# A change to a kernel

A Trainium2 kernel in Tile. Each change is traced through the code before it is run; then its result is given, and at the end why.

## The inputs

From the reference program:

~~~python
D_MODEL = 2048
BATCH = 1
SEQ = 256
DEPTH = 1
ATT_HEADS = 8
ATT_QK_DIM = 128
ATT_V_DIM = 2 * ATT_QK_DIM
ATT_WIDTH = ATT_HEADS * ATT_V_DIM
ATT_Q_WIDTH = ATT_HEADS * 2 * ATT_QK_DIM
Q_BLOCK = 128
SSM_HEADS = 32
SSM_HEAD_DIM = 64
SSM_WIDTH = SSM_HEADS * SSM_HEAD_DIM
SSM_GROUPS = 4
SSM_STATE = 128
SSM_CONV = 4
SSM_CHUNK = 128
SSM_CONV_DIM = SSM_WIDTH + 2 * SSM_GROUPS * SSM_STATE
MIX_WIDTH = ATT_WIDTH + SSM_WIDTH
IN_WIDTH = 2 * ATT_Q_WIDTH + ATT_WIDTH + SSM_WIDTH + SSM_CONV_DIM + SSM_HEADS
D_FF = -(-8 * D_MODEL // (3 * 256)) * 256
RMS_EPS = 1e-6
SUB_EPS = 1e-5
kernel_name = "hymba_diffattn_ssd_hybrid_block"
_first_inputs = setup_inputs
_narrow_inputs = setup_inputs
~~~

The reference program's inputs, by name, type and shape:

~~~text
x: float32 [1, 256, 2048]
norm_mix_w: float32 [1, 2048]
w_in: float32 [1, 2048, 11296]
lambda_q1: float32 [1, 128]
lambda_k1: float32 [1, 128]
lambda_q2: float32 [1, 128]
lambda_k2: float32 [1, 128]
subln_w: float32 [1, 256]
conv_w: float32 [1, 4, 3072]
conv_b: float32 [1, 3072]
dt_bias: float32 [1, 32]
a_log: float32 [1, 32]
d_skip: float32 [1, 32]
ssm_norm_w: float32 [1, 2048]
w_out: float32 [1, 4096, 2048]
norm_ffn_w: float32 [1, 2048]
w_gate: float32 [1, 2048, 5632]
w_up: float32 [1, 2048, 5632]
w_down: float32 [1, 5632, 2048]
norm_final_w: float32 [2048]
~~~

## The kernel

This version passes the check below.

~~~python
import math
from contextlib import ExitStack
import numpy as np
import concourse.bass as bass
import concourse.tile as tile
from concourse import mybir
from concourse._compat import with_exitstack
F32 = mybir.dt.float32
F32R = mybir.dt.float32r
AF = mybir.ActivationFunctionType
ALU = mybir.AluOpType
AX = mybir.AxisListType
PSUM = bass.MemoryType.PSUM
P = 128
D = 2048
T = 256
KT = D // P
AH = 8
SH = 32
SG = 4
NCONV = 24
DFF = 5632
NF = DFF // 512
MIX_ORDER = (4, 5, 6, 0, 1, 2, 7, 3)
LAM0 = 0.8 - 0.6 * math.exp(-0.3 * 0)
QSC = 128.0 ** -0.5
MASKED = -1e37
C_MIX, C_FFN, C_CW, C_CB, C_LAM = 0, 16, 32, 128, 152
NCOLS = 156
R_DTB, R_ALOG, R_DSK, R_SUB, R_SSM, R_FIN = 0, 32, 64, 96, 352, 2400
NROWS = 4448
K_ID, K_U, K_G, K_ND = 0, 128, 256, 384
NCST = 640
@with_exitstack
def block_kernel(ctx: ExitStack, tc: tile.TileContext, wst, xT, xtm, cols, rows, cst, out):
    nc = tc.nc
    V, A, G, PE = nc.vector, nc.scalar, nc.gpsimd, nc.tensor
    base = ctx.enter_context(tc.tile_pool(name="base", bufs=1))
    psp = ctx.enter_context(tc.tile_pool(name="psp", bufs=4, space=PSUM))
    def pst():
        return psp.tile([P, 512], F32, tag="ps", name="ps")
    def pmm():
        return psp.tile([P, 512], F32, tag="mm", name="pm")
    def pad(pool, n):
        pool.tile([P, n], F32, name="pad")
    def f32(ap):
        return ap.bitcast(F32)
    def mul(o, a, b):
        V.tensor_tensor(o, a, b, op=ALU.mult)
    def add(o, a, b):
        V.tensor_tensor(o, a, b, op=ALU.add)
    def stt(o, a, s, b, op0, op1):
        V.scalar_tensor_tensor(out=o, in0=a, scalar=s, in1=b, op0=op0, op1=op1)
    def bc_in(ap, n):
        return ap.unsqueeze(2).to_broadcast([ap.shape[0], ap.shape[1], n])
    def bc_out(ap, n):
        return ap.unsqueeze(1).to_broadcast([ap.shape[0], n, ap.shape[1]])
    colt = base.tile([P, NCOLS], F32, name="colt")
    cs = base.tile([P, NCST], F32, name="cs")
    rowt = base.tile([P, R_SSM], F32, name="rowt")
    nhalf = base.tile([P, 2], F32, name="nhalf")
    ones = base.tile([P, P], F32, name="ones")
    A.dma_start(colt, cols)
    G.memset(nhalf, -0.5)
    G.memset(ones, 1.0)
    ident = cs[:, K_ID:K_ID + P]
    U = cs[:, K_U:K_U + P]
    nd = cs[:, K_ND:K_ND + 2 * P]
    def rsqrt(o, ssq, n, eps):
        w = ssq.shape[1]
        G.tensor_scalar(out=o, in0=ssq, scalar1=1.0 / n, scalar2=eps, op0=ALU.mult, op1=ALU.add)
        G.tensor_tensor(out=o, in0=o, in1=nhalf[:, 0:w], op=ALU.pow)
    NCHUNK = wst.shape[0]
    raws, parts, loaded, ready = {}, {}, set(), set()
    def w_dma(i, pieces=1):
        if i >= NCHUNK or i in loaded:
            return
        loaded.add(i)
        raw = base.tile([P, 2048], F32, tag="raw", name="raw", bufs=3)
        raws[i] = raw
        n = 2048 // pieces
        for j in range(pieces):
            nc.sync.dma_start(raw[:, j * n:(j + 1) * n], wst[i, :, j * n:(j + 1) * n])
    def w_split(i):
        if i >= NCHUNK or i in ready:
            return
        ready.add(i)
        raw = raws.pop(i)
        got = []
        for hf in range(2):
            r = raw[:, hf * 1024:(hf + 1) * 1024]
            hi = base.tile([P, 1024], F32R, tag="whi", name="whi", bufs=4)
            lo = base.tile([P, 1024], F32R, tag="wlo", name="wlo", bufs=4)
            A.copy(hi, r)
            V.tensor_tensor(lo, r, f32(hi), op=ALU.subtract)
            got.append((hi, lo))
        parts[i] = got
    class Side:
        def __init__(self):
            self.tasks, self.ran = [], -1
        def later(self, cost, fn, wait=0):
            self.tasks.append((cost, fn, Stream.i + wait if wait else None))
        def drain(self, budget):
            while self.tasks and budget > 0:
                cost, fn, came = self.tasks[0]
                if came is not None and (Stream.i < came or Stream.i == self.ran):
                    break
                self.tasks.pop(0)
                fn()
                self.ran = Stream.i
                budget -= cost
            return budget
    ssd, att = Side(), Side()
    def drain(budget):
        ssd.drain(att.drain(budget))
    def drain_all(q):
        while q.tasks:
            q.ran = -1
            q.tasks = [(c, fn, None) for c, fn, _ in q.tasks]
            q.drain(1e9)
    class Stream:
        i = 0
    def step(mm, budget, post=None):
        i = Stream.i
        w_dma(i)
        w_dma(i + 1)
        w_dma(i + 2)
        w_split(i)
        w_split(i + 1)
        mm(parts.pop(i))
        if post is not None:
            post()
        drain(budget)
        Stream.i += 1
    def mm_feat(pm, hl):
        def run(got):
            for hf in range(2):
                hi, lo = got[hf]
                for k in range(8):
                    kk = hf * 8 + k
                    c = slice(k * P, (k + 1) * P)
                    PE.matmul(pm, hi[:, c], hl[:, kk, :], start=(kk == 0), stop=False)
                    PE.matmul(pm[:, 0:T], lo[:, c], hl[:, kk, 0:T], start=False, stop=(kk == KT - 1))
        return run
    def mm_tok(pms, hl, k0, first, last, toks=(0, 1)):
        def run(got):
            for hf in range(2):
                hi, lo = got[hf]
                for t in toks:
                    for k in range(2):
                        kk = k0 + hf * 2 + k
                        w = slice(k * 512, (k + 1) * 512)
                        xh = hl[:, kk, t * P:(t + 1) * P]
                        xl = hl[:, kk, T + t * P:T + (t + 1) * P]
                        s = first and hf == 0 and k == 0
                        e = last and hf == 1 and k == 1
                        PE.matmul(pms[t], xh, hi[:, w], start=s, stop=False)
                        PE.matmul(pms[t], xh, lo[:, w], start=False, stop=False)
                        PE.matmul(pms[t], xl, hi[:, w], start=False, stop=e)
        return run
    xhl = base.tile([P, KT, 2 * T], F32R, tag="xhl", name="xhl")
    dramp = ctx.enter_context(tc.tile_pool(name="dramp", bufs=1, space=bass.MemoryType.DRAM))
    phase_mix, phase_a, phase_att = ExitStack(), ExitStack(), ExitStack()
    mixp = phase_mix.enter_context(tc.tile_pool(name="mixp", bufs=1, side="right"))
    mixt = mixp.tile([P, 32, T], F32, name="mixt")
    pt = phase_att.enter_context(tc.tile_pool(name="pt", bufs=1))
    pa = phase_a.enter_context(tc.tile_pool(name="pa", bufs=1))
    A.copy(nhalf[:, 1:2], nhalf[:, 0:1])
    warm = psp.tile([P, 512], F32, tag="ps", name="warm")
    for _ in range(9):
        PE.matmul(warm[:, 0:P], ones, ones, start=True, stop=True)
    loaded.add(0)
    raws[0] = base.tile([P, 2048], F32, tag="raw", name="raw", bufs=3)
    xrs = []
    for qd in range(4):
        xr = pt.tile([P, 4, T], F32, tag="v", name="xr", bufs=2)
        xrs.append(xr)
        if qd == 0:
            for k in range(4):
                nc.sync.dma_start(xr[:, k, :], xT[:, k, :])
                nc.sync.dma_start(raws[0][:, k * 512:(k + 1) * 512], wst[0, :, k * 512:(k + 1) * 512])
        else:
            nc.sync.dma_start(xr, xT[:, qd * 4:(qd + 1) * 4, :])
            w_dma(qd, 2)
    nc.sync.dma_start(cs, cst)
    nc.sync.dma_start(rowt, rows[:, 0:R_SSM].to_broadcast([P, R_SSM]))
    def x_split(k):
        xr = xrs[k // 4][:, k % 4, :]
        w = colt[:, C_MIX + k:C_MIX + k + 1]
        A.activation(xhl[:, k, 0:T], xr, AF.Copy, scale=w)
        stt(xhl[:, k, T:2 * T], xr, w, f32(xhl[:, k, 0:T]), ALU.mult, ALU.subtract)
    pm0 = [pmm() for _ in range(4)]
    for qd in range(4):
        got = []
        for j in range(4):
            k = qd * 4 + j
            x_split(k)
            if qd == 0:
                r = raws[0][:, j * 512:(j + 1) * 512]
                hi = base.tile([P, 1024], F32R, tag="whi", name="whi", bufs=4)
                lo = base.tile([P, 1024], F32R, tag="wlo", name="wlo", bufs=4)
                A.copy(hi[:, 0:512], r)
                V.tensor_tensor(lo[:, 0:512], r, f32(hi[:, 0:512]), op=ALU.subtract)
                got.append((hi, lo, 0))
        if qd == 0:
            raws.pop(0)
        else:
            w_split(qd)
            for hi, lo in parts.pop(qd):
                got += [(hi, lo, 0), (hi, lo, 512)]
        for j in range(4):
            k = qd * 4 + j
            hi, lo, o = got[j]
            for c in range(4):
                w = slice(o + c * P, o + (c + 1) * P)
                PE.matmul(pm0[c], hi[:, w], xhl[:, k, :], start=(k == 0), stop=False)
                PE.matmul(pm0[c][:, 0:T], lo[:, w], xhl[:, k, 0:T], start=False, stop=(k == KT - 1))
    Stream.i = 4
    w_dma(4)
    w_dma(5)
    ssq = pt.tile([P, 2, 2], F32, name="ssq")
    def sum_squares():
        for t in range(2):
            for j in range(2):
                xr = pt.tile([P, 1024], F32, tag="v", name="xs", bufs=2)
                nc.sync.dma_start(xr, xtm[t, :, j * 1024:(j + 1) * 1024])
                A.activation(xr, xr, AF.Square, accum_out=ssq[:, t, j:j + 1])
    rstd = pt.tile([P, 2], F32, name="rstd")
    rs0 = pt.tile([P, 2], F32, name="rs0")
    rbc = pt.tile([P, T], F32, name="rbc")
    rbq = pt.tile([P, T], F32, name="rbq")
    def diag_tokens(pool, r, tag="dg", n=P):
        dgs = [pool.tile([P, n], F32, tag=tag, name="dg", bufs=2)[:, 0:P] for _ in range(2)]
        for t in range(2):
            V.tensor_scalar_mul(dgs[t], ident, r[:, t:t + 1])
        return dgs
    def bcast_tokens(dgs, o):
        ps = pst()
        for t in range(2):
            PE.matmul(ps[:, t * P:(t + 1) * P], ones, dgs[t], start=True, stop=True)
        A.copy(o, ps[:, 0:T])
    nlam = pt.tile([P, 1], F32, name="nlam")
    lp = pt.tile([P, 2], F32, name="lp")
    le = pt.tile([P, 2], F32, name="le")
    sub08 = pt.tile([P, T], F32, name="sub08")
    def make_rstd():
        add(rs0, ssq[:, :, 0], ssq[:, :, 1])
        rsqrt(rstd, rs0, D, 1e-6)
        return diag_tokens(pt, rstd)
    def make_scales(dgs):
        bcast_tokens(dgs, rbc)
        V.tensor_scalar_mul(rbq, rbc, QSC)
        mul(lp, colt[:, C_LAM:C_LAM + 2], colt[:, C_LAM + 2:C_LAM + 4])
        ps = pst()
        PE.matmul(ps[:, 0:2], ones, lp, start=True, stop=True)
        A.activation(le, ps[:, 0:2], AF.Exp)
        V.tensor_sub(nlam, le[:, 1:2], le[:, 0:1])
        V.tensor_scalar_add(nlam, nlam, -LAM0)
        V.tensor_scalar_mul(sub08, rowt[:, R_SUB:R_SUB + T], 1.0 - LAM0)
    def evict_sum(pool, pm, o):
        r = pool.tile([P, T], F32, tag="evr", name="evr", bufs=2)
        A.copy(r, pm[:, T:2 * T])
        add(o, pm[:, 0:T], r)
    def evict_feat(pool, pm, o, scale):
        evict_sum(pool, pm, o)
        mul(o, o, scale)
    dt = pa.tile([P, 2, SH], F32, name="dt")
    adt = pa.tile([P, 2, SH], F32, name="adt")
    acs = pa.tile([P, 2, SH], F32, name="acs")
    acd = dramp.tile([SH, T], F32, name="acd")
    dec0 = pa.tile([P, SH], F32, name="dec0")
    ea1 = pa.tile([P, SH], F32, name="ea1")
    def flat(ap):
        return ap.rearrange("p a b -> p (a b)")
    def make_dt(pm):
        dr = pa.tile([P, T], F32, tag="up", name="dr", bufs=2)
        evict_feat(pt, pm, dr, rbc)
        ps = pst()
        for t in range(2):
            PE.transpose(ps[:, t * SH:(t + 1) * SH], dr[0:SH, t * P:(t + 1) * P], ident[0:SH, 0:SH])
        s = [pa.tile([P, 2, SH], F32, tag=f"dts{j}", name=f"dts{j}") for j in range(4)]
        v, e, t2, pl = s
        for t in range(2):
            add(v[:, t, :], ps[:, t * SH:(t + 1) * SH], rowt[:, R_DTB:R_DTB + SH])
        stt(e, v, -1.0, v, ALU.mult, ALU.min)
        A.activation(e, e, AF.Exp)
        V.tensor_scalar_add(t2, e, 2.0)
        V.reciprocal(t2, t2)
        mul(e, e, t2)
        mul(t2, e, e)
        V.tensor_scalar_mul(pl, t2, 1.0 / 15.0)
        for c in (13, 11, 9, 7, 5, 3):
            stt(pl, pl, 1.0 / c, t2, ALU.add, ALU.mult)
        stt(pl, pl, 1.0, e, ALU.add, ALU.mult)
        V.tensor_scalar_max(v, v, 0.0)
        stt(dt, pl, 2.0, v, ALU.mult, ALU.add)
        ae = pa.tile([P, SH], F32, name="ae")
        A.activation(ae, rowt[:, R_ALOG:R_ALOG + SH], AF.Exp)
        stt(adt, dt, -1.0, bc_out(ae, 2), ALU.mult, ALU.mult)
        ps = pst()
        PE.matmul(ps[:, 0:SH], cs[:, K_G:K_G + P], adt[:, 0, :], start=True, stop=True)
        for c in range(2):
            PE.matmul(ps[:, (c + 1) * SH:(c + 2) * SH], U, adt[:, c, :], start=True, stop=True)
        A.activation(dec0, ps[:, 0:SH], AF.Exp)
        A.activation(ea1, ps[:, 2 * SH:3 * SH], AF.Exp)
        V.tensor_copy(flat(acs), ps[:, SH:3 * SH])
        ps = pst()
        for c in range(2):
            PE.transpose(ps[0:SH, c * P:(c + 1) * P], acs[:, c, :], ident)
        act = pa.tile([SH, T], F32, name="act")
        A.copy(act, ps[0:SH, 0:T])
        nc.sync.dma_start(acd, act)
    def conv(pm, j, o):
        up = pa.tile([P, T + 3], F32, tag="up", name="up", bufs=2)
        G.memset(up[:, 0:3], 0.0)
        evict_feat(pt, pm, up[:, 3:T + 3], rbc)
        acc = pa.tile([P, T], F32, tag="acc", name="acc", bufs=2)
        cw = lambda s: colt[:, C_CW + s * NCONV + j:C_CW + s * NCONV + j + 1]
        A.activation(acc, up[:, 0:T], AF.Identity, scale=cw(0), bias=colt[:, C_CB + j:C_CB + j + 1])
        for s in range(1, 4):
            stt(acc, up[:, s:s + T], cw(s), acc, ALU.mult, ALU.add)
        A.activation(o, acc, AF.Silu)
    def ssm_group(g):
        h0 = g * 8
        Bf = pa.tile([P, T], F32, tag="Bf", name="Bf", bufs=2)
        Cf = pa.tile([P, T], F32, tag="Cf", name="Cf", bufs=2)
        Bt = pa.tile([P, P], F32, tag="Bt", name="Bt", bufs=2)
        y = pa.tile([P, 2, 512], F32, tag="y", name="y", bufs=1)
        X = pa.tile([P, 2, 512], F32, tag="X", name="X", bufs=1)
        cbm = pa.tile([P, 2, P], F32, tag="cbm", name="cbm", bufs=1)
        st = pa.tile([P, 512], F32, tag="st", name="st", bufs=1)
        pxs = {}
        def q8(ap):
            return ap.rearrange("p (h q) -> p h q", q=64)
        def bt():
            ps = pst()
            PE.transpose(ps[:, 0:P], Bf[:, 0:P], ident)
            V.tensor_copy(Bt, ps[:, 0:P])
        def cb():
            ps = pst()
            for c in range(2):
                s = slice(c * P, (c + 1) * P)
                PE.matmul(ps[:, s], Bf[:, s], Cf[:, s], start=True, stop=True)
            mul(cbm, ps[:, 0:T].rearrange("p (c l) -> p c l", c=2), bc_out(U, 2))
        def xs_block(b, sil):
            for c in range(2):
                if b == 0:
                    pxs[c] = pst()
                PE.transpose(pxs[c][:, b * P:(b + 1) * P], sil[:, c * P:(c + 1) * P], ident)
        def xs_done():
            for c in range(2):
                mul(q8(X[:, c, :]), q8(pxs[c]), bc_in(dt[:, c, h0:h0 + 8], 64))
                mul(q8(y[:, c, :]), q8(pxs[c]), bc_in(rowt[:, R_DSK + h0:R_DSK + h0 + 8], 64))
        def state():
            Xd = pa.tile([P, 512], F32, tag="Xd", name="Xd", bufs=1)
            mul(q8(Xd), q8(X[:, 0, :]), bc_in(dec0[:, h0:h0 + 8], 64))
            ps = pst()
            PE.matmul(ps, Bt, Xd, start=True, stop=True)
            A.copy(st, ps)
        ys = {}
        def diag(c, hh):
            keep = {}
            def run():
                L = pa.tile([P, 4, P], F32, tag="L", name="L", bufs=2)
                for r in range(4):
                    h = hh * 4 + r
                    V.tensor_scalar(out=L[:, r, :], in0=acr[0][:, h, c * P:(c + 1) * P],
                                    scalar1=acs[:, c, h0 + h:h0 + h + 1], scalar2=0.0,
                                    op0=ALU.subtract, op1=ALU.min)
                A.activation(flat(L), flat(L), AF.Exp)
                mul(L, L, bc_out(cbm[:, c, :], 4))
                keep[0] = L
            def run2():
                if hh == 0:
                    ys[c] = pst()
                for r in range(4):
                    w = slice((hh * 4 + r) * 64, (hh * 4 + r + 1) * 64)
                    PE.matmul(ys[c][:, w], keep[0][:, r, :], X[:, c, w], start=True, stop=True)
            return run, run2
        def y_done(c):
            def run():
                add(y[:, c, :], ys[c], y[:, c, :])
                if c == 1:
                    ps = pst()
                    PE.matmul(ps, Cf[:, P:T], st, start=True, stop=True)
                    yo = pa.tile([P, 512], F32, tag="Xd", name="yo", bufs=1)
                    mul(q8(yo), q8(ps), bc_in(ea1[:, h0:h0 + 8], 64))
                    add(y[:, c, :], y[:, c, :], yo)
            return run
        def gate(t, pz):
            s = pa.tile([P, 512], F32, tag="sz", name="sz", bufs=2)
            A.activation(s, pz, AF.Silu, scale=rstd[:, t:t + 1])
            def run():
                mul(s, y[:, t, :], s)
                q = pa.tile([P, 2], F32, tag="zq", name="zq", bufs=2)
                jk = pst()
                A.activation(jk, s, AF.Square, accum_out=q[:, 0:1])
                rsqrt(q[:, 1:2], q[:, 0:1], 512, 1e-5)
                stt(s, s, q[:, 1:2], wz[0], ALU.mult, ALU.mult)
            def run2():
                ps = pst()
                for b in range(4):
                    PE.transpose(ps[:, b * P:(b + 1) * P], s[:, b * P:(b + 1) * P], ident)
                A.copy(mixt[:, 16 + 4 * g:20 + 4 * g, t * P:(t + 1) * P], ps.rearrange("p (b t) -> p b t", b=4))
            return run, run2
        wz, acr = [], []
        def rows_in():
            wz.append(pa.tile([P, 512], F32, tag="wz", name="wz", bufs=1))
            nc.sync.dma_start(wz[0], rows[:, R_SSM + g * 512:R_SSM + (g + 1) * 512].to_broadcast([P, 512]))
            acr.append(pa.tile([P, 8, T], F32, tag="acr", name="acr", bufs=1))
            row = acd[h0:h0 + 8, :].rearrange("h t -> (h t)").unsqueeze(0).to_broadcast([P, 8 * T])
            nc.sync.dma_start(acr[0], row.rearrange("p (h t) -> p h t", h=8))
        def run_group(budget):
            ssd.later(0, rows_in)
            for what in range(6):
                pm = pmm()
                if what == 0:
                    post = lambda pm=pm: (conv(pm, 16 + g, Bf), ssd.later(0.3, bt, 2))
                elif what == 1:
                    post = lambda pm=pm: (conv(pm, 20 + g, Cf), ssd.later(0.4, cb, 2))
                else:
                    b = what - 2
                    def post(pm=pm, b=b):
                        sil = pa.tile([P, T], F32, tag="sil", name="sil", bufs=3)
                        conv(pm, 4 * g + b, sil)
                        ssd.later(0.1, lambda: xs_block(b, sil), 2)
                step(mm_feat(pm, xhl), budget, post)
            ssd.later(2.4, xs_done, True)
            ssd.later(0.7, state, True)
            tasks = [diag(c, hh) for c in range(2) for hh in range(2)]
            for j in range(4):
                ssd.later(1.4, tasks[j][0], j == 0)
                if j > 0:
                    ssd.later(0.1, tasks[j - 1][1], True)
                if j == 2:
                    ssd.later(0.6, y_done(0), True)
            ssd.later(0.1, tasks[3][1], True)
            ssd.later(1.8, y_done(1), True)
            pz = [pmm(), pmm()]
            for kq in range(4):
                post = None
                if kq == 3:
                    def post():
                        two = [gate(t, pz[t]) for t in range(2)]
                        for part in range(2):
                            for t in range(2):
                                ssd.later(1.3 - 1.2 * part, two[t][part], t == 0)
                step(mm_tok(pz, xhl, kq * 4, kq == 0, kq == 3), budget, post)
        return run_group
    def attention_pair(pr, budget, before_v=None):
        qk = {}
        vh = pt.tile([P, 2, 512], F32R, tag="v", name="vh", bufs=2)
        vl = pt.tile([P, 2, 512], F32R, tag="v", name="vl", bufs=2)
        def head(hh):
            h = 2 * pr + hh
            slope = 2.0 ** -(h + 1)
            def scores(qb):
                st = {}
                def run1():
                    nk = P * (qb + 1)
                    ps = pst()
                    for c in range(2):
                        PE.matmul(ps[:, c * nk:(c + 1) * nk], qk[hh, 0, c][:, qb * P:(qb + 1) * P],
                                  qk[hh, 1, c][:, 0:nk], start=True, stop=True)
                    sc = pt.tile([P, 2, T], F32, tag="sc", name="sc", bufs=2)
                    stt(sc[:, :, 0:nk], bc_out(nd[:, T - nk:T], 2), slope,
                        ps[:, 0:2 * nk].rearrange("p (c k) -> p c k", c=2), ALU.mult, ALU.add)
                    sm = pt.tile([P, 8], F32, tag="sm", name="sm", bufs=4)
                    V.tensor_reduce(out=sm[:, 0:2], in_=sc[:, :, 0:nk], op=ALU.max, axis=AX.X, negate=True)
                    for c in range(2):
                        A.activation(sc[:, c, 0:nk], sc[:, c, 0:nk], AF.Exp, bias=sm[:, c:c + 1],
                                     accum_out=sm[:, 2 + c:3 + c])
                    V.reciprocal(sm[:, 4:6], sm[:, 2:4])
                    stt(sm[:, 6:7], sm[:, 2:3], nlam, sm[:, 5:6], ALU.mult, ALU.mult)
                    stt(sc[:, 0, 0:nk], sc[:, 1, 0:nk], sm[:, 6:7], sc[:, 0, 0:nk], ALU.mult, ALU.add)
                    st["sm"], st["sc"] = sm, sc
                def run2():
                    nk = P * (qb + 1)
                    sc = st["sc"]
                    ps2 = pst()
                    for b in range(qb + 1):
                        PE.transpose(ps2[:, b * P:(b + 1) * P], sc[:, 0, b * P:(b + 1) * P], ident)
                    ph = pt.tile([P, 2 * P], F32R, tag="ph", name="ph", bufs=4)
                    pl = pt.tile([P, 2 * P], F32R, tag="pl", name="pl", bufs=4)
                    A.copy(ph[:, 0:nk], ps2[:, 0:nk])
                    V.tensor_tensor(pl[:, 0:nk], ps2[:, 0:nk], f32(ph[:, 0:nk]), op=ALU.subtract)
                    st["p"] = ph, pl
                def run3():
                    sm, (ph, pl) = st["sm"], st["p"]
                    po = pst()
                    for b in range(qb + 1):
                        k, w = slice(b * P, (b + 1) * P), slice(hh * T, (hh + 1) * T)
                        PE.matmul(po[:, 0:T], ph[:, k], vh[:, b, w], start=(b == 0), stop=False)
                        PE.matmul(po[:, 0:T], ph[:, k], vl[:, b, w], start=False, stop=False)
                        PE.matmul(po[:, 0:T], pl[:, k], vh[:, b, w], start=False, stop=(b == qb))
                    o = pt.tile([P, T], F32, tag="o", name="o", bufs=2)
                    A.activation(po[:, T:2 * T], po[:, 0:T], AF.Square, scale=sm[:, 4:5], accum_out=sm[:, 7:8])
                    A.activation(o, po[:, 0:T], AF.Copy, scale=sm[:, 4:5])
                    rg = pt.tile([P, 1], F32, tag="rg", name="rg", bufs=2)
                    rsqrt(rg, sm[:, 7:8], T, 1e-5)
                    stt(o, o, rg, sub08, ALU.mult, ALU.mult)
                    st["o"] = o
                def run4():
                    o = st["o"]
                    ps3 = pst()
                    for b in range(2):
                        PE.transpose(ps3[:, b * P:(b + 1) * P], o[:, b * P:(b + 1) * P], ident)
                    A.copy(mixt[:, 2 * h:2 * h + 2, qb * P:(qb + 1) * P],
                           ps3[:, 0:T].rearrange("p (b t) -> p b t", b=2))
                return [(1.8, run1), (0.1, run2), (0.5, run3), (0.1, run4)]
            return scores(0), scores(1)
        def queue(two, parts):
            for part in parts:
                for qb in range(2):
                    cost, fn = two[qb][part]
                    att.later(cost, fn, qb == 0)
        def qk_tile(hh, w, c):
            qk[hh, w, c] = pt.tile([P, T], F32, tag=f"qk{w}{c}", name=f"qk{w}{c}", bufs=2)
            return qk[hh, w, c]
        def qk_steps(hh):
            for w in range(2):
                for c in range(2):
                    pm = pmm()
                    def post():
                        evict_feat(pt, pm, qk_tile(hh, w, c), rbq if w == 0 else rbc)
                    step(mm_feat(pm, xhl), budget, post)
        def first_steps():
            w_split(4)
            dgs = []
            for w in range(2):
                for c in range(2):
                    evict_sum(pt, pm0[2 * w + c], qk_tile(0, w, c))
            for w in range(2):
                for c in range(2):
                    pm = pmm()
                    def post():
                        evict_sum(pt, pm, qk_tile(1, w, c))
                        if (w, c) == (0, 0):
                            sum_squares()
                        elif (w, c) == (0, 1):
                            dgs.extend(make_rstd())
                        elif (w, c) == (1, 0):
                            make_scales(dgs)
                            for ww in range(2):
                                for cc in range(2):
                                    mul(qk[0, ww, cc], qk[0, ww, cc], rbc if ww else rbq)
                                    if (1, ww, cc) in qk:
                                        mul(qk[1, ww, cc], qk[1, ww, cc], rbc if ww else rbq)
                            heads.append(head(0))
                            queue(heads[0], (0, 1))
                        else:
                            mul(qk[1, w, c], qk[1, w, c], rbc)
                    step(mm_feat(pm, xhl), budget, post)
            heads.append(head(1))
            queue(heads[1], (0, 1))
        heads = []
        if pr == 0:
            first_steps()
        for hh in range(2 if pr else 0):
            qk_steps(hh)
            heads.append(head(hh))
            queue(heads[hh], (0, 1))
        if before_v is not None:
            before_v()
        pv = [pmm(), pmm()]
        for kq in range(4):
            post = None
            if kq == 3:
                def post():
                    for t in range(2):
                        A.activation(vh[:, t, :], pv[t], AF.Copy, scale=rstd[:, t:t + 1])
                        stt(vl[:, t, :], pv[t], rstd[:, t:t + 1], f32(vh[:, t, :]), ALU.mult, ALU.subtract)
                    for two in heads:
                        queue(two, (2, 3))
            step(mm_tok(pv, xhl, kq * 4, kq == 0, kq == 3), budget, post)
    BUD = 2.4
    attention_pair(0, BUD)
    pdt = pmm()
    step(mm_feat(pdt, xhl), BUD, lambda: make_dt(pdt))
    ssm_group(0)(BUD)
    attention_pair(1, BUD)
    ssm_group(1)(BUD)
    attention_pair(2, BUD)
    ssm_group(2)(BUD)
    ssm_group(3)(BUD)
    NE = 5
    mixhl = {}
    split = set()
    def mix_split(kq):
        if kq in split:
            return
        split.add(kq)
        m = mixt[:, kq * 4:kq * 4 + 4, :]
        A.copy(mixhl[kq][:, :, 0:T], m)
        V.tensor_tensor(mixhl[kq][:, :, T:2 * T], m, f32(mixhl[kq][:, :, 0:T]), op=ALU.subtract)
    def ssd_done():
        drain_all(ssd)
        phase_a.close()
        pb = phase_mix.enter_context(tc.tile_pool(name="pb", bufs=1, side="right"))
        for kq in MIX_ORDER[:NE]:
            mixhl[kq] = pb.tile([P, 4, 2 * T], F32R, name=f"mixhl{kq}")
        pad(pb, 208)
        for kq in MIX_ORDER[:3]:
            ssd.later(2.3, lambda kq=kq: mix_split(kq), True)
    attention_pair(3, BUD, ssd_done)
    sq = base.tile([P, 2, 4], F32, name="sq")
    phase_late = ExitStack()
    for n in range(4):
        pms = [pmm(), pmm()]
        for j, kq in enumerate(MIX_ORDER):
            if n == 0:
                mix_split(kq)
                if j == NE - 1:
                    drain_all(att)
                    phase_att.close()
                    px = ctx.enter_context(tc.tile_pool(name="px", bufs=1))
                    pad(px, 472)
                    pl = phase_late.enter_context(tc.tile_pool(name="pl", bufs=1))
                    for m in MIX_ORDER[NE:]:
                        mixhl[m] = pl.tile([P, 4, 2 * T], F32R, name=f"mixhl{m}")
                    x1 = px.tile([P, 2, D], F32, name="x1")
                    nc.sync.dma_start(x1, xtm.rearrange("t p d -> p t d"))
                    x1hl = base.tile([P, KT, 2 * T], F32R, tag="xhl", name="x1hl")
                if j < 7:
                    mix_split(MIX_ORDER[j + 1])
            post = None
            if j == 7:
                def post(n=n, pms=pms):
                    for t in range(2):
                        xx = x1[:, t, n * 512:(n + 1) * 512]
                        add(xx, pms[t], xx)
                        ps = pst()
                        for b in range(4):
                            PE.transpose(ps[:, b * P:(b + 1) * P], xx[:, b * P:(b + 1) * P], ident)
                        jk = pst()
                        A.activation(jk, xx, AF.Square, accum_out=sq[:, t, n:n + 1])
                        for b in range(4):
                            k = 4 * n + b
                            w = colt[:, C_FFN + k:C_FFN + k + 1]
                            o = x1hl[:, k, :]
                            A.activation(o[:, t * P:(t + 1) * P], ps[:, b * P:(b + 1) * P], AF.Copy, scale=w)
                            stt(o[:, T + t * P:T + (t + 1) * P], ps[:, b * P:(b + 1) * P], w,
                                f32(o[:, t * P:(t + 1) * P]), ALU.mult, ALU.subtract)
            step(mm_tok(pms, mixhl[kq], 0, j == 0, j == 7), BUD, post)
    phase_late.close()
    phase_mix.close()
    rst2 = base.tile([P, 2], F32, name="rst2")
    V.tensor_reduce(out=rst2, in_=sq, op=ALU.add, axis=AX.X)
    rsqrt(rst2, rst2, D, 1e-6)
    pc = ctx.enter_context(tc.tile_pool(name="pc", bufs=1))
    pad(pc, 512)
    hhl = pc.tile([P, 4 * NF, 2 * T], F32R, name="hhl")
    rbc2 = pc.tile([P, T], F32, name="rbc2")
    dgs2 = diag_tokens(pc, rst2, "s", T)
    for f in range(4 * NF):
        pg, pu = pmm(), pmm()
        got = []
        def post_gate():
            if f == 0:
                bcast_tokens(dgs2, rbc2)
            s = pc.tile([P, T], F32, tag="s", name="s", bufs=2)
            got.append(s)
            evict_feat(pc, pg, s, rbc2)
            A.activation(s, s, AF.Silu)
        def post_up():
            s = got[0]
            u = pc.tile([P, T], F32, tag="u", name="u", bufs=1)
            evict_feat(pc, pu, u, rbc2)
            mul(u, u, s)
            A.copy(hhl[:, f, 0:T], u)
            V.tensor_tensor(hhl[:, f, T:2 * T], u, f32(hhl[:, f, 0:T]), op=ALU.subtract)
        step(mm_feat(pg, x1hl), 0, post_gate)
        step(mm_feat(pu, x1hl), 0, post_up)
    wf = base.tile([P, D], F32, tag="xhl", name="wf")
    nc.sync.dma_start(wf, rows[:, R_FIN:R_FIN + D].to_broadcast([P, D]))
    sq3 = base.tile([P, 2, 4], F32, name="sq3")
    early = base.tile([P, 2], F32, name="early")
    rst3 = base.tile([P, 2], F32, name="rst3")
    def add_out(n, pms, t):
        w = slice(n * 512, (n + 1) * 512)
        xx = x1[:, t, w]
        add(xx, pms[t], xx)
        jk = pst()
        A.activation(jk, xx, AF.Square, accum_out=sq3[:, t, n:n + 1])
        if n < 3:
            mul(xx, xx, wf[:, w])
    def finish(t):
        r = rst3[:, t:t + 1]
        G.tensor_scalar(out=r, in0=sq3[:, t, 3:4], scalar1=1.0 / D, scalar2=early[:, t:t + 1], op0=ALU.mult, op1=ALU.add)
        G.tensor_tensor(out=r, in0=r, in1=nhalf[:, 0:1], op=ALU.pow)
        for j in (0, 1, 3, 2):
            w = slice(j * 512, (j + 1) * 512)
            xx = x1[:, t, w]
            if j == 3:
                stt(xx, xx, r, wf[:, w], ALU.mult, ALU.mult)
            elif j == 0:
                V.tensor_scalar_mul(xx, xx, r)
            else:
                A.activation(xx, xx, AF.Copy, scale=r)
            nc.sync.dma_start(out[t, :, w], xx)
    for n in range(4):
        pms = [pmm(), pmm()]
        for kq in range(NF - 2 if n == 3 else NF):
            post = None
            if kq == NF - 1:
                def post(n=n, pms=pms):
                    for t in range(2):
                        add_out(n, pms, t)
            step(mm_tok(pms, hhl, kq * 4, kq == 0, kq == NF - 1), 0, post)
    for t in range(2):
        V.tensor_reduce(out=early[:, t:t + 1], in_=sq3[:, t, 0:3], op=ALU.add, axis=AX.X)
    V.tensor_scalar(out=early, in0=early, scalar1=1.0 / D, scalar2=1e-6, op0=ALU.mult, op1=ALU.add)
    i = Stream.i
    w_split(i)
    w_split(i + 1)
    for t in range(2):
        for j in range(2):
            mm_tok(pms, hhl, (NF - 2 + j) * 4, False, j == 1, [t])(parts[i + j])
        add_out(3, pms, t)
        finish(t)
def _layout(x, norm_mix_w, w_in, lambda_q1, lambda_k1, lambda_q2, lambda_k2, subln_w, conv_w, conv_b, dt_bias,
            a_log, d_skip, ssm_norm_w, w_out, norm_ffn_w, w_gate, w_up, w_down, norm_final_w):
    def feat(w, c0):
        return w[:, c0:c0 + P].reshape(KT, P, P).transpose(1, 0, 2).reshape(P, 2048)
    def tok(w, kq, c0):
        return w[kq * 512:(kq + 1) * 512, c0:c0 + 512].reshape(4, P, 512).transpose(1, 0, 2).reshape(P, 2048)
    wi = w_in[0]
    chunks = []
    def pair(g):
        got = []
        for h in (2 * g, 2 * g + 1):
            four = [feat(wi, base + h * 256 + c * P) for base in (0, 2048) for c in range(2)]
            if h == 0:
                four = np.stack(four).reshape(4, P, 4, 4, P).transpose(2, 1, 3, 0, 4).reshape(4, P, 2048)
            got += list(four)
        return got + [tok(wi, kq, 4096 + g * 512) for kq in range(4)]
    def group(g):
        got = [feat(wi, 8192 + 2048 + g * P), feat(wi, 8192 + 2560 + g * P)]
        got += [feat(wi, 8192 + (4 * g + b) * P) for b in range(4)]
        return got + [tok(wi, kq, 6144 + g * 512) for kq in range(4)]
    chunks += pair(0) + [feat(np.pad(wi[:, 11264:11296], ((0, 0), (0, P - SH))), 0)] + group(0)
    chunks += pair(1) + group(1) + pair(2) + group(2) + group(3) + pair(3)
    for n in range(4):
        chunks += [tok(w_out[0], kq, n * 512) for kq in MIX_ORDER]
    for f in range(4 * NF):
        chunks += [feat(w_gate[0], f * P), feat(w_up[0], f * P)]
    for n in range(4):
        chunks += [tok(w_down[0], kq, n * 512) for kq in range(NF)]
    wst = np.stack(chunks)
    xT = np.ascontiguousarray(x[0].T.reshape(KT, P, T).transpose(1, 0, 2))
    xtm = np.ascontiguousarray(x[0].reshape(2, P, D))
    cols = np.concatenate([
        norm_mix_w[0].reshape(16, P).T, norm_ffn_w[0].reshape(16, P).T,
        conv_w[0].reshape(4 * NCONV, P).T, conv_b[0].reshape(NCONV, P).T,
        lambda_q1[0][:, None], lambda_q2[0][:, None], lambda_k1[0][:, None], lambda_k2[0][:, None]], axis=1)
    rows = np.concatenate([dt_bias[0], a_log[0], d_skip[0], subln_w[0], ssm_norm_w[0], norm_final_w])[None, :]
    i = np.arange(P)
    dist = 128 + i[:, None] - np.arange(2 * P)[None, :]
    cst = np.concatenate([
        np.eye(P), (i[:, None] <= i[None, :]), (i[:, None] > i[None, :]),
        np.where(dist >= 0, -dist, MASKED)], axis=1).astype(np.float32)
    c = np.ascontiguousarray
    return {"wst": wst, "xT": xT, "xtm": xtm, "cols": c(cols), "rows": c(rows), "cst": cst}
def kernel(**inputs):
    import concourse.bacc as bacc
    from concourse.bass_utils import run_bass_kernel_spmd
    laid = _layout(**{k: np.asarray(v) for k, v in inputs.items()})
    nc = bacc.Bacc("TRN2", target_bir_lowering=False, num_devices=1)
    arrays, args = {}, []
    for name, a in laid.items():
        arrays[f"in_{name}"] = a
        args.append(nc.dram_tensor(f"in_{name}", a.shape, mybir.dt.from_np(a.dtype), kind="ExternalInput").ap())
    out = nc.dram_tensor("out_0", (2, P, D), F32, kind="ExternalOutput").ap()
    with tile.TileContext(nc, schedule_with_timeline_sim=True) as tc:
        block_kernel(tc, *args, out)
    r = run_bass_kernel_spmd(nc, [arrays], core_ids=[0])
    return r.results[0]["out_0"].reshape(1, T, D)
~~~

## The check

Each version is built for the chip and then run in the instruction-level simulator with its race detector on. The run must end, and the outputs must be finite and agree with the reference within bounds. A version can fail by a data race, a semaphore race, a deadlock, NaN or inf, wrong values, a read of memory that it has not written, or a refusal by the build. The simulator fills memory that was never written with NaN and refuses most reads of bytes that still belong to an earlier tile. Tile gives a tile its slot at its first write; tiles of one tag take their slots in the order in which the code first writes them, while other ready work may be reordered; a deadlock over slots is found when the kernel is built. The race detector takes semaphore waits and drains, with what follows from them, as order. Queue order serves between TensorE's matmuls and transposes, except in the row-tile case below; on another engine it does not order a compute instruction's write after an earlier compute instruction's read, whatever the distance. It also counts as data races, when nothing orders them, two engines on one PSUM bank and 32-partition quadrant, reads included; two matmuls from different row tiles of one tiling mode into one bank and quadrant; and two Pool instructions in which different Q7 cores both read or both write the same 16 partitions, the cores being counted from each operand's start partition. A wait on an engine's compute instruction covers its earlier compute instructions. Most reads of SBUF or PSUM bytes last written under another tensor's name are refused, padding included.

## Change 1, to the kernel above

~~~diff
--- before.py
+++ after.py
@@ -681,13 +681,12 @@
         xx = x1[:, t, w]
         add(xx, pms[t], xx)
         jk = pst()
-        A.activation(jk, xx, AF.Square, accum_out=sq3[:, t, n:n + 1])
+        A.activation(jk, xx, AF.Square, scale=D ** -0.5, accum_out=sq3[:, t, n:n + 1])
         if n < 3:
             mul(xx, xx, wf[:, w])
     def finish(t):
         r = rst3[:, t:t + 1]
-        G.tensor_scalar(out=r, in0=sq3[:, t, 3:4], scalar1=1.0 / D, scalar2=early[:, t:t + 1], op0=ALU.mult, op1=ALU.add)
-        G.tensor_tensor(out=r, in0=r, in1=nhalf[:, 0:1], op=ALU.pow)
+        G.scalar_tensor_tensor(out=r, in0=sq3[:, t, 3:4], scalar=early[:, t:t + 1], in1=nhalf[:, 0:1], op0=ALU.add, op1=ALU.pow)
         for j in (0, 1, 3, 2):
             w = slice(j * 512, (j + 1) * 512)
             xx = x1[:, t, w]
@@ -697,7 +696,8 @@
                 V.tensor_scalar_mul(xx, xx, r)
             else:
                 A.activation(xx, xx, AF.Copy, scale=r)
-            nc.sync.dma_start(out[t, :, w], xx)
+            q = A if t == 1 and j in (1, 2) else nc.sync
+            q.dma_start(out[t, :, w], xx)
     for n in range(4):
         pms = [pmm(), pmm()]
         for kq in range(NF - 2 if n == 3 else NF):
@@ -709,7 +709,7 @@
             step(mm_tok(pms, hhl, kq * 4, kq == 0, kq == NF - 1), 0, post)
     for t in range(2):
         V.tensor_reduce(out=early[:, t:t + 1], in_=sq3[:, t, 0:3], op=ALU.add, axis=AX.X)
-    V.tensor_scalar(out=early, in0=early, scalar1=1.0 / D, scalar2=1e-6, op0=ALU.mult, op1=ALU.add)
+    V.tensor_scalar_add(early, early, 1e-6)
     i = Stream.i
     w_split(i)
     w_split(i + 1)
~~~

### Trace

1. Hunk by hunk.
 - `add_out`: the Square gains `scale=D ** -0.5`. It touches `sq3[:, t, n]` and the PSUM scratch `jk`, tag "ps".
 - `finish`, first part: two Pool instructions on `r` become one `G.scalar_tensor_tensor` reading `sq3[:, t, 3:4]`, `early[:, t:t+1]` and `nhalf[:, 0:1]`, and writing `rst3[:, t:t+1]`.
 - `finish`, output: for t = 1 and j = 1 or 2, the store is issued from `A`; the others stay on `nc.sync`.
 - After the n loop: `early` gets only `+ 1e-6`, in place, as [P, 2].
 No tile, tag, shape or loop count is altered.

2. Is the arithmetic the same? ACTIVATE computes func(scale * in + bias), as the Trainium skill's page "ScalarE: Activation LUTs" states, so Square gives (x / sqrt(2048))², which is x²/2048. The accumulator therefore holds a partial mean. For n = 0, 1, 2 those go to `sq3[:, t, 0:3]`. The `tensor_reduce` sums them into `early[:, t]`, and 1e-6 is added once per column. The removed form was (s0+s1+s2)/D + 1e-6, then s3/D + early. The new one is m0+m1+m2 + 1e-6, then m3 + early. They are equal up to rounding.

3. Is every Square scaled alike? `add_out` is the only writer of `sq3`: it is called in `post` for n = 0, 1, 2, and by hand as `add_out(3, pms, t)`. For n = 3 the stream loop runs kq 0..8, so `kq == NF - 1` = 10 never occurs and no second call happens. `sq`, with its `rsqrt(rst2, rst2, D, 1e-6)`, is another tensor and still divides by D. Consistent.

4. Does the fused operation take its operands in the right order? With the file's `stt` convention it is (in0 op0 scalar) op1 in1: (m3 + early) pow (-0.5). For pow the base is the intermediate and the exponent is in1, matching the removed `in0=r, in1=nhalf[:, 0:1], op=ALU.pow`. The base is at least 1e-6, so it is positive, and no NaN or inf arises. `nhalf[:, 0:1]` is written by `G.memset(nhalf, -0.5)`; the A copy writes column 1 only, with the same value.

5. Is the fused instruction legal on Pool? All four operands are SBUF fp32, [128, 1], starting at partition 0; none is in PSUM, which Pool cannot reach. Pool already takes a pointer scalar in the removed `tensor_scalar` and already runs `pow` in `tensor_tensor`. The combination of both in `scalar_tensor_tensor` on this engine is new. The Trainium skill does not say whether Pool takes that opcode; no printed line refuses it. This remains as residual doubt.

6. Are there Pool hazards? The t = 0 and t = 1 instructions write different columns of `rst3` and start at partition 0, so core k touches 16k..16k+15 in each and no foreign core meets those partitions. The old in-place read after write on Pool is gone. `sq3[:, t, 3]` comes from A and `early` from V; Tile records both accesses and waits on them. `add_out(3, pms, 1)` writes column 3 of t = 1, which the t = 0 read does not touch.

7. `V.tensor_scalar_add(early, early, 1e-6)` follows two reduces on V. Tile tracks that read-after-write and supplies its semaphore, as it did for the removed `tensor_scalar`. The immediate form is already used on `nlam`.

8. The stores. For t = 1, j order 0, 1, 3, 2:
 - j = 0: V scales, sync stores.
 - j = 1: A scales, A stores.
 - j = 3: V, sync.
 - j = 2: A scales, A stores.
 Does queue order on A stand in for a wait? Issue does not mean completion, so the DMA needs the ACTIVATE's semaphore; the DMA is a separate tracked instruction under Tile, whose waits cover its read of `xx`. Nothing writes `x1` afterwards. The four 512-column slices of `out[1]` are disjoint, so two queues need no mutual order. A as issuer is already present in `A.dma_start(colt, cols)`, is plain HWDGE with fp32 on both sides, and the kernel-tail drain covers completion.

9. Could slots block? `jk` still takes one "ps" slot per call and `pms` is unchanged; A's added DMAs wait on A's own earlier copies, which depend on `r` and V. No cycle forms.

10. Weighing: numerics match, order is carried by Tile's tracking, and space is unchanged. The riskiest new access is the Pool `scalar_tensor_tensor`; its operands are legal SBUF columns written beforehand by `add_out`, the `early` lines and the memset. The expected outcome is a pass, with a build refusal of that Pool opcode as the main alternative.

Verdict before the run: it passes the check (chance of passing: 82 in 100).

### Result

The version was refused by the build.

~~~text
ValueError: I-12528: Engine Pool is invalid for TensorScalarPtr instruction. Must be DVE. A scalar_tensor_tensor runs only on the Vector engine (DVE), and the compiler refuses the program. Use nc.vector.scalar_tensor_tensor
  line 775, in kernel: block_kernel(tc, *args, out)
  line 720, in block_kernel: finish(t)
  line 689, in finish: G.scalar_tensor_tensor(out=r, in0=sq3[:, t, 3:4], scalar=early[:, t:t + 1], in1=nhalf[:, 0:1], op0=ALU.add, op1=ALU.pow)
~~~

## Trying a fix

The message refuses engine Pool for a TensorScalarPtr instruction and names `G.scalar_tensor_tensor` in `finish`, at line 689, reached from `finish(t)` at line 720. It says that a `scalar_tensor_tensor` runs only on the Vector engine. The change brought the call in when it folded add and `pow` into one instruction; step 5 left its legality as a doubt. Every other `scalar_tensor_tensor` goes through `stt`, which uses `V`. A repair can compute (`sq3` + `early`) to the power -0.5 in a form that Pool takes. Moving the line to `V` would rest on `pow` there, which no printed line runs. The exponent is constant, so no second tensor is needed: `G.tensor_scalar` with `early` as pointer scalar keeps one Pool instruction.

~~~diff
--- before.py
+++ after.py
@@ -687,5 +687,5 @@
     def finish(t):
         r = rst3[:, t:t + 1]
-        G.scalar_tensor_tensor(out=r, in0=sq3[:, t, 3:4], scalar=early[:, t:t + 1], in1=nhalf[:, 0:1], op0=ALU.add, op1=ALU.pow)
+        G.tensor_scalar(out=r, in0=sq3[:, t, 3:4], scalar1=early[:, t:t + 1], scalar2=-0.5, op0=ALU.add, op1=ALU.pow)
         for j in (0, 1, 3, 2):
             w = slice(j * 512, (j + 1) * 512)
~~~

The passing kernel already ran `G.tensor_scalar` with `early` as a pointer scalar beside an immediate, and `pow` on Pool in `tensor_tensor`. The new line joins the two; `pow` inside Pool's `tensor_scalar` is untried in the printed code and is the main risk. The base is at least 1e-6, so the result stays finite. No tile or slot is added. The stores from `A` have not run yet, but their reads of `xx` are tracked. A pass is likely. Chance of passing: 80 in 100.

The patched version was refused by the build.

~~~text
AssertionError: tensor_scalar on nc.gpsimd: op0=add and op1=pow must each be one of bypass, add, subtract, mult, max, min, is_equal, is_gt, is_ge, is_le, is_lt, the Pool engine's TENSOR_SCALAR op set (neuron-cc: NCC_IXCG966 "Instruction engine check failed (Pool)"; a bit-vector op pair is a Vector-engine-only form there, NCC_IBIR766). not_equal and the bit-vector ops run on nc.vector.tensor_scalar; divide, pow, mod and abs_max on neither engine's tensor_scalar
  line 775, in kernel: block_kernel(tc, *args, out)
  line 720, in block_kernel: finish(t)
  line 689, in finish: G.tensor_scalar(out=r, in0=sq3[:, t, 3:4], scalar1=early[:, t:t + 1], scalar2=-0.5, op0=ALU.add, op1=ALU.pow)
~~~

### A second try, on top of the first

The first fault is gone, since Pool is no longer asked for a `scalar_tensor_tensor`, but the patch fell short: it put `pow` into a form that cannot hold it. The message refuses `tensor_scalar` on nc.gpsimd at line 689 because `op1=pow` lies outside the Pool op set it lists; `add` is in that set. It adds that `pow` is in neither engine's `tensor_scalar`, so moving that line to `V` would fail too. The patched line brought this on. `pow` already runs on Pool as `G.tensor_tensor` in `rsqrt` and in the removed line of `finish`. A repair can therefore put the sum in `r` first, then use that `tensor_tensor` against `nhalf[:, 0:1]`. The helper `add` on `V` supplies the sum and keeps the Pool part at one instruction.

~~~diff
--- before.py
+++ after.py
@@ -687,5 +687,6 @@
     def finish(t):
         r = rst3[:, t:t + 1]
-        G.tensor_scalar(out=r, in0=sq3[:, t, 3:4], scalar1=early[:, t:t + 1], scalar2=-0.5, op0=ALU.add, op1=ALU.pow)
+        add(r, sq3[:, t, 3:4], early[:, t:t + 1])
+        G.tensor_tensor(out=r, in0=r, in1=nhalf[:, 0:1], op=ALU.pow)
         for j in (0, 1, 3, 2):
             w = slice(j * 512, (j + 1) * 512)
~~~

Both forms occur in the passing kernel: `add` on `V` over SBUF columns, as in `make_rstd`, and `pow` as a Pool `tensor_tensor` in place on `r`. The sum crosses from `V` to Pool, and Tile tracks that dependency through `rst3`; t = 0 and t = 1 use different columns. No tile or slot is added. What remains untried is the scaled Square and the two stores issued from `A`, whose reads of `xx` Tile also tracks. A pass is expected. Chance of passing: 94 in 100.

The patched version passed the check.

The run confirms that splitting the refused instruction builds and passes; the patched version was not run on a chip. The patch cures the fault for the check. It gives up the single fused instruction: `finish` has two again, with Pool's part reduced to the `pow`, and the sum now passes from `V` to Pool. The scaled Square and the stores from `A` passed with it but were not tested alone. The printed lines show no other place to mend.

## Why change 1 failed

The deciding rule comes from the build's message: a `scalar_tensor_tensor` runs only on the Vector engine, whatever its operands, values, order or slots. Before the change, `finish` kept on Pool to `G.tensor_scalar` and `G.tensor_tensor`, both accepted there with the operations they were given, and the helper `stt` always issued from `V`. The first try met a second rule of the build: `pow` is not in the `tensor_scalar` op set of Pool, though Pool takes it in `tensor_tensor`.

On a chip. The build refuses this version, so no program exists and nothing reaches a chip.

The trace in hindsight. Step 5 went wrong. It noted that "The combination of both in `scalar_tensor_tensor` on this engine is new", then closed on "no printed line refuses it" and kept only "residual doubt". Step 10 named a build refusal of the opcode as the main alternative, yet expected a pass on the placement and writers of its operands, which say nothing about the opcode's engine.

The printed code gave a hint: every other `scalar_tensor_tensor` goes through `stt`, bound to `V`, while Pool's arithmetic is only `tensor_scalar` and `tensor_tensor`. That is a warning rather than a proof; the rule itself is known from the message. The first try made a like slip, taking `pow` in one Pool opcode as a sign that another would accept it. Steps 2, 3 and 8, on the scaling and the stores, agree with the patched version, which keeps those edits; step 4's base and exponent for `pow` also remain there, without the fused instruction.

To carry over. When a change gives an engine an opcode, or an operation within an opcode, that it did not run before, check that the engine takes that opcode with that operation, apart from its operands: `scalar_tensor_tensor` is accepted only on the Vector engine, and `tensor_scalar` takes `pow` on neither Pool nor the Vector engine.
